# A change to a kernel

A Trainium2 kernel in Tile. Each change is traced through the code before it is run; then its result is given, and at the end why.

## The inputs

From the reference program:

~~~python
D_MODEL = 1024
BATCH = 1
SEQ = 1024
DEPTH = 2
DEC_BATCH = 8
DEC_SEQ = 1
PAST_LEN = 1024
PAGE_SIZE = 128
N_EVEN = (DEPTH + 1) // 2
N_ODD = DEPTH // 2
CHUNK = 128
A_WIDTH = D_MODEL
A_GROUPS = 4
B_WIDTH = D_MODEL
CONV_WIDTH = 31
MLA_HEADS = 8
Q_LORA = D_MODEL // 2
KV_LORA = D_MODEL // 4
QK_NOPE = 128
QK_ROPE = 64
V_HEAD = 128
ROPE_THETA = 10000.0
ATTN_SCALE = (QK_NOPE + QK_ROPE) ** -0.5
FFN_HIDDEN = ((8 * D_MODEL // 3 + 255) // 256) * 256
EPS = 1e-6
kernel_name = "hybrid_gmlp_conformer_mla_decode_step"
~~~

The reference program's inputs, by name, type and shape:

~~~text
x_prompt: float32 [1, 1024, 1024]
x_sample: float32 [8, 1, 1024]
cache_ckv: float32 [1, 80, 128, 256]
cache_kpe: float32 [1, 80, 128, 64]
page_table: int32 [8, 8]
state_conv: float32 [1, 8, 30, 1024]
norm_mix: float32 [2, 1024]
norm_ffn: float32 [2, 1024]
norm_final: float32 [1024]
w_in_ab: float32 [1, 1024, 4096]
gmlp_ln_g: float32 [1, 1024]
gmlp_ln_b: float32 [1, 1024]
w_spatial: float32 [1, 4, 128, 128]
b_spatial: float32 [1, 4, 128]
conv_w: float32 [1, 31, 1024]
conv_b: float32 [1, 1024]
conv_ln_g: float32 [1, 1024]
conv_ln_b: float32 [1, 1024]
w_out_ab: float32 [1, 2048, 1024]
w_in_c: float32 [1, 1024, 832]
q_norm: float32 [1, 512]
kv_norm: float32 [1, 256]
w_uq: float32 [1, 512, 1536]
w_uk: float32 [1, 256, 8, 128]
w_uv: float32 [1, 256, 8, 128]
w_out_c: float32 [1, 1024, 1024]
w_gate: float32 [2, 1024, 2816]
w_up: float32 [2, 1024, 2816]
w_down: float32 [2, 2816, 1024]
~~~

## The kernel

This version passes the check below. Parts that the changes do not touch are left out, as marked.

~~~python
from contextlib import ExitStack
import numpy as np
import concourse.bass as bass
import concourse.tile as tile
from concourse import mybir
from concourse.masks import make_identity
from concourse._compat import with_exitstack
F32 = mybir.dt.float32
F32R = mybir.dt.float32r
BF16 = mybir.dt.bfloat16
I32 = mybir.dt.int32
AF = mybir.ActivationFunctionType
ALU = mybir.AluOpType
AX = mybir.AxisListType
P = 128
D = 1024
KT = D // P
SEQ = 1024
NB = 8
T = SEQ + NB
CH = [(0, 384), (384, 384), (768, 264)]
FT = 22
GROUPS = [2, 4, 4, 4, 4, 4]
HEADS = 8
TAPS = 31
EPS = 1e-6
NTMP = 7
NVB = 10
NTB = 4
SCALE = 192.0 ** -0.5
NEG = -1.0e30
UNITS = []
for _m in range(8):
    UNITS += [("zb", _m), ("zg", _m)]
for _q in range(4):
    UNITS += [("zv", _q, 0), ("zv", _q, 1)]
UNITS += [("zu", _m) for _m in range(8)]
UNITS += [("oa", _m) for _m in range(8)]
UNITS += [("ob", _m) for _m in range(8)]
def _ffn_units(layer):
    j = 0
    for g in GROUPS:
        for i in range(j, j + g):
            UNITS.append(("fg", layer, i))
            UNITS.append(("fu", layer, i))
        if g == 4:
            for q in range(4):
                UNITS.append(("fd", layer, j, g, q))
        else:
            for q in range(2):
                UNITS.append(("fd", layer, j, g, q))
        j += g
_ffn_units(0)
UNITS += [("cq", _m) for _m in range(4)] + [("kpe", 0), ("ckv", 0), ("ckv", 1)]
UNITS += [("uq", _i) for _i in (4, 5, 0, 1, 2, 3)]
UNITS += [("uk", 0), ("uv", 0), ("uk", 1), ("uv", 1)]
UNITS += [("oc", _g, _q) for _g in range(2) for _q in range(4)]
_ffn_units(1)
UIDX = {u: i for i, u in enumerate(UNITS)}
VC = {}
# ... lines 61 to 65 left out
NV = _n
@with_exitstack
def hybrid_step(ctx: ExitStack, tc: tile.TileContext,
# ... lines 69 to 72 left out
    PSUM = bass.MemoryType.PSUM
    ACT, DVE, PE, POOL = nc.scalar, nc.vector, nc.tensor, nc.gpsimd
    const = ctx.enter_context(tc.tile_pool(name="const", bufs=1))
    o_s = const.tile([P, HEADS, NB], F32, name="o_s")
    actp = ctx.enter_context(tc.tile_pool(name="actp", bufs=1))
    wp = ctx.enter_context(tc.tile_pool(name="wp", bufs=1))
    ident = const.tile([P, P], F32, name="ident")
    make_identity(nc, ident)
    ones = const.tile([P, P], F32, name="ones")
    nc.gpsimd.memset(ones, 1.0)
    eps_t = const.tile([P, 1], F32, name="eps_t")
    nc.gpsimd.memset(eps_t, EPS)
    vec = const.tile([P, NV], F32, name="vec")
    nc.gpsimd.dma_start(vec, vecs)
    def col(name, k):
        return vec[:, VC[name] + k: VC[name] + k + 1]
    acts = {}
    def open_act_b():
        acts["pool"] = tc.alloc_tile_pool(name="actb", bufs=1, side="right", reuse_waits="tile")
        acts["hib"] = acts["pool"].tile([P, 4, T], F32R, name="act_hib")
        acts["lob"] = acts["pool"].tile([P, 4, T], F32R, name="act_lob")
    acts["hia"] = actp.tile([P, 4, T], F32R, name="act_hia")
    acts["loa"] = actp.tile([P, 4, T], F32R, name="act_loa")
    open_act_b()
    def ah(k, a, e):
        return acts["hia"][:, k, a:e] if k < 4 else acts["hib"][:, k - 4, a:e]
    def al(k, a, e):
        return acts["loa"][:, k, a:e] if k < 4 else acts["lob"][:, k - 4, a:e]
    WR, WS = 2, 4
    wstate = {"dma": 0, "split": 0}
    wraw, wtiles = {}, {}
    def w_dma():
        i = wstate["dma"]
        if i >= len(UNITS):
            return
        t = wp.tile([P, 1024], F32, tag="wraw", name="wraw", bufs=WR)
        nc.sync.dma_start(t, W[i])
        wraw[i] = t
        wstate["dma"] += 1
    def w_next():
        i = wstate["split"]
        if i >= len(UNITS):
            return
        while wstate["dma"] <= i:
            w_dma()
        raw = wraw.pop(i)
        hi = wp.tile([P, 1024], F32R, tag="whi", name="whi", bufs=WS)
        lo = wp.tile([P, 1024], F32R, tag="wlo", name="wlo", bufs=WS)
# ... lines 121 to 125 left out
    def unit(u):
        i = UIDX[u]
        assert i in wtiles, (u, i, wstate)
        return wtiles[i]
    def unit_done(u):
        del wtiles[UIDX[u]]
        w_next()
    class Env:
        pass
    env = Env()
    def mm3(ps, wh, wl, ah, al, first, last):
        PE.matmul(ps, wh, ah, start=first, stop=False, skip_group_check=True)
        PE.matmul(ps, wh, al, start=False, stop=False, skip_group_check=True)
        PE.matmul(ps, wl, ah, start=False, stop=last, skip_group_check=True)
    def split(dst_hi, dst_lo, src):
        ACT.copy(dst_hi, src)
        DVE.tensor_tensor(dst_lo, src, dst_hi.bitcast(F32), ALU.subtract)
    def mmtile(shape=None, dt=F32):
        return env.psum.tile(shape or [P, 512], dt, tag="mm", name="mm", bufs=env.nmm)
    def auxtile():
        return env.psum.tile([P, 512], F32, tag="aux", name="aux", bufs=env.naux)
    def tmp():
        return env.tmp.tile([P, 512], F32, tag="t", name="t", bufs=env.ntmp)
    def acctile():
        return env.tmp.tile([P, 384], F32, tag="acc", name="acc", bufs=2)
    def small():
        return env.tmp.tile([P, 4], F32, tag="sm", name="sm", bufs=2)
    def sumsq(srcs, n):
        acc = acctile()
        for i, s in enumerate(srcs):
            if i == 0:
                ACT.activation(acc[:, :n], s, AF.Square)
            else:
                t = tmp()
                ACT.activation(t[:, :n], s, AF.Square)
                DVE.tensor_tensor(acc[:, :n], acc[:, :n], t[:, :n], ALU.add)
        return acc
    def rstd_rows(acc, n, width):
        blocks = [(b, min(P, n - b * P)) for b in range((n + P - 1) // P)]
        pst = auxtile()
        for b, w in blocks:
            PE.matmul(pst[:w, b:b + 1], acc[:, b * P:b * P + w], ones[:, 0:1], start=True, stop=True)
        r = small()
        full = len([1 for b, w in blocks if w == P])
        ACT.activation(r[:, :full], pst[:, :full], AF.Sqrt, bias=eps_t, scale=1.0 / width)
        if full < len(blocks):
            w = blocks[-1][1]
            ACT.activation(r[:w, full:full + 1], pst[:w, full:full + 1], AF.Sqrt, bias=eps_t[:w], scale=1.0 / width)
        DVE.reciprocal(r[:, :full], r[:, :full])
        if full < len(blocks):
            DVE.reciprocal(r[:w, full:full + 1], r[:w, full:full + 1])
        dg = tmp()
        for b, w in blocks:
            DVE.tensor_scalar(dg[:w, b * P:b * P + w], ident[:w, :w], r[:w, b:b + 1], None, ALU.mult)
        prs = auxtile()
        for b, w in blocks:
            PE.matmul(prs[:, b * P:b * P + w], ones[:w, :], dg[:w, b * P:b * P + w], start=True, stop=True)
        return prs
    def rms_to_act(xap, c, gname):
        c0, n = CH[c]
        acc = sumsq([xap(k, c0, n) for k in range(KT)], n)
        prs = rstd_rows(acc, n, D)
        for k in range(KT):
            t = tmp()
            DVE.scalar_tensor_tensor(t[:, :n], xap(k, c0, n), col(gname, k), prs[:, :n], ALU.mult, ALU.mult)
            split(ah(k, c0, c0 + n), al(k, c0, c0 + n), t[:, :n])
    def gemm_act(u, c, ps):
        wh, wl = unit(u)
        c0, n = CH[c]
        for k in range(KT):
            mm3(ps[:, :n], wh[:, k * P:(k + 1) * P], wl[:, k * P:(k + 1) * P],
                ah(k, c0, c0 + n), al(k, c0, c0 + n), k == 0, k == KT - 1)
    def blocks_act(us, evac, chunk_outer, pump=None, after=None):
        if chunk_outer:
            for c in range(3):
                for u in us:
# ... lines 202 to 204 left out
                    if pump:
                        pump()
                    if c == 2:
                        unit_done(u)
                if after:
                    after(c)
        else:
            for u in us:
                for c in range(3):
                    ps = mmtile()
                    gemm_act(u, c, ps)
                    evac(u, c, ps)
                    if pump:
                        pump()
                unit_done(u)
    env.nmm, env.naux, env.ntmp = 6, 2, NTMP
    env.psum = ctx.enter_context(tc.tile_pool(name="psum", bufs=1, space=PSUM))
    env.tmp = ctx.enter_context(tc.tile_pool(name="tmp", bufs=1))
    x_spill = tc.dram_tile([KT, P, T], F32, name="x_spill")
    qn_spill = tc.dram_tile([HEADS, P, SEQ], F32, name="qn_spill")
    qp_spill = tc.dram_tile([2, 2, P, T], F32, name="qp_spill")
    xstack = ExitStack()
    xpool = xstack.enter_context(tc.tile_pool(name="xpool", bufs=1, reuse_waits="tile"))
    XT = xpool.tile([P, KT, T], F32, name="XT")
    def xap(k, c0, n):
        return XT[:, k, c0:c0 + n]
    for c0, n in CH:
        for k in range(KT):
            nc.sync.dma_start(XT[:, k, c0:c0 + n], xT[k][:, c0:c0 + n])
        if c0 == 0:
            for _ in range(WR):
                w_dma()
    with ExitStack() as ph:
        p1 = ph.enter_context(tc.tile_pool(name="p1", bufs=1, reuse_waits="tile"))
        def cacc():
            return p1.tile([P, SEQ], F32, tag="cacc", name="cacc", bufs=2)
        G = p1.tile([P, KT, 30 + T], F32, name="G")
        cw = p1.tile([P, KT, TAPS], F32, name="cw")
        nc.gpsimd.dma_start(cw, convw.rearrange("p (k t) -> p k t", t=TAPS))
        wsT = p1.tile([P, 4, P], F32, name="wsT")
        nc.gpsimd.dma_start(wsT, wst)
        bsB = p1.tile([P, 4, P], F32, name="bsB")
        nc.gpsimd.dma_start(bsB, bsp.rearrange("o (g i) -> o g i", i=P).broadcast_to([P, 4, P]))
        w00B = p1.tile([NB, 4], F32, name="w00B")
# ... lines 249 to 253 left out
        w8 = p1.tile([NB, 4, NB], F32, name="w8")
        for g in range(4):
            DVE.tensor_scalar(w8[:, g, :], ident[:NB, :NB], w00B[:, g:g + 1], None, ALU.mult)
        conv_ops = []
        def conv_pair(i0):
            accs = [cacc(), cacc()]
            def first(i, a):
                DVE.tensor_scalar(a, G[:, i, 0:SEQ], cw[:, i, 0:1], col("cb", i), ALU.mult, ALU.add)
            def tap(i, a, k):
                out = a if k < TAPS - 1 else G[:, i, 30:30 + SEQ]
                DVE.scalar_tensor_tensor(out, G[:, i, k:k + SEQ], cw[:, i, k:k + 1], a, ALU.mult, ALU.add)
            def tail(i):
                nc.gpsimd.dma_start(o_conv[:, i, :], G[:, i, SEQ:SEQ + 30])
            for j in range(2):
                yield lambda j=j: tail(i0 + j)
            for j in range(2):
                yield lambda j=j: first(i0 + j, accs[j])
            for k in range(1, TAPS):
                for j in range(2):
                    yield lambda j=j, k=k: tap(i0 + j, accs[j], k)
        active = []
        PUMP = [0.0]
        def pump(rate=2.2):
            PUMP[0] += rate
            while PUMP[0] >= 1.0:
                PUMP[0] -= 1.0
                while active:
                    if isinstance(active[0], int):
                        active[0] = conv_pair(active[0])
                    f = next(active[0], None)
                    if f is None:
                        active.pop(0)
                        continue
                    f()
                    break
        def pair(m, c):
            c0, n = CH[c]
            pb, pg = mmtile(), mmtile()
            gemm_act(("zg", m), c, pg)
            sg = tmp()
            ACT.activation(sg[:, :n], pg[:, :n], AF.Sigmoid)
            gemm_act(("zb", m), c, pb)
            DVE.tensor_tensor(G[:, m, 30 + c0:30 + c0 + n], pb[:, :n], sg[:, :n], ALU.mult)
            pump(4.0)
        def pair_done(m):
            unit_done(("zb", m))
            unit_done(("zg", m))
            if m % 2 == 1:
                active.append(m - 1)
        for c in range(3):
            rms_to_act(xap, c, "nm0")
# ... lines 305 to 315 left out
        for h in range(4):
            st = tmp()
            sv = st[:, :2 * NB * TAPS].rearrange("p (k b t) -> p k b t", k=2, b=NB)
            nc.gpsimd.dma_start(sv, state[:, 2 * h:2 * h + 2])
            DVE.tensor_copy(sv[:, :, :, TAPS - 1], G[:, 2 * h:2 * h + 2, 30 + SEQ:30 + T])
            nc.gpsimd.dma_start(o_convs[:, 2 * h:2 * h + 2], sv)
            pr = tmp()
            pv = pr[:, :2 * NB * TAPS].rearrange("p (k b t) -> p k b t", k=2, b=NB)
            for k in range(2):
                kk = 2 * h + k
                DVE.tensor_tensor(pv[:, k], sv[:, k], cw[:, kk:kk + 1, :].broadcast_to([P, NB, TAPS]), ALU.mult)
            rd = p1.tile([P, 2, NB], F32, tag="rd", name="rd", bufs=1)
            DVE.tensor_reduce(rd, pv, AX.X, ALU.add)
            for k in range(2):
                kk = 2 * h + k
                DVE.tensor_scalar(G[:, kk, 30 + SEQ:30 + T], rd[:, k, :], col("cb", kk), None, ALU.add)
        NTOK = 9
        vsum = p1.tile([P, NTOK, 4], F32, name="vsum")
        vss2 = [tmp(), tmp()]
        def vss(a, e):
            return vss2[a // 512][:NB, a % 512:a % 512 + e - a]
        vst = p1.tile([P, 3, NTOK], F32, name="vst")
        for q in range(4):
            u0, u1 = ("zv", q, 0), ("zv", q, 1)
            for n in range(NTOK):
                w = P if n < 8 else NB
                ps = mmtile()
                for k in range(KT):
# ... lines 344 to 346 left out
                    r = slice(kk * 256, kk * 256 + 256)
                    PE.matmul(ps[:w, :256], vah, wh[:, r], start=k == 0, stop=False, skip_group_check=True)
                    PE.matmul(ps[:w, :256], vah, wl[:, r], start=False, stop=False, skip_group_check=True)
                    PE.matmul(ps[:w, :256], val, wh[:, r], start=False, stop=k == KT - 1, skip_group_check=True)
                if n < 8:
                    ACT.activation(XT[:, 2 * q:2 * q + 2, n * P:(n + 1) * P],
# ... lines 353 to 360 left out
        vsq = p1.tile([NB, 2], F32, name="vsq")
        for n in range(NTOK):
# ... lines 363 to 365 left out
            jk = env.tmp.tile([P, D], BF16, tag="t", name="t", bufs=env.ntmp)
# ... lines 367 to 393 left out
        def gate(m, c):
# ... lines 395 to 397 left out
            if c == 0:
                Tb = p1.tile([P, P], F32, tag="Tb", name="Tb", bufs=4)
# ... lines 400 to 418 left out
        def evac_u(u, c, ps):
            c0, n = CH[c]
            ut = tmp()
            ACT.activation(ut[:, :n], ps[:, :n], AF.Gelu_apprx_tanh)
            utiles[(u[1], c)] = ut
            pending.append((u[1], c))
            if len(pending) > 2:
                gate(*pending.pop(0))
        pending = []
        def after_u(c):
            while pending:
                gate(*pending.pop(0))
            c0, n = CH[c]
            for m in range(8):
                split(ah(m, c0, c0 + n), al(m, c0, c0 + n), XT[:, m, c0:c0 + n])
                nc.gpsimd.dma_start(XT[:, m, c0:c0 + n], xT[m][:, c0:c0 + n])
# ... lines 435 to 438 left out
        def add_x(m, c, ps):
            c0, n = CH[c]
            DVE.tensor_tensor(XT[:, m, c0:c0 + n], ps[:, :n], XT[:, m, c0:c0 + n], ALU.add)
        blocks_act([("oa", m) for m in range(4)], lambda u, c, ps: add_x(u[1], c, ps), True, pump)
        def after_oa(c):
            if c == 0:
                while active:
                    pump(4.0)
            ln_conv(c)
# ... lines 448 to 469 left out
    def ffn(layer, final):
        with ExitStack() as ph:
            NS = 5
            p2 = ph.enter_context(tc.tile_pool(name="p2", bufs=1, reuse_waits="tile"))
            hid = {}
            def hidden(j, c):
                c0, n = CH[c]
                if j not in hid:
                    hid[j] = (p2.tile([P, T], F32R, tag="hh", name="hh", bufs=NS),
                              p2.tile([P, T], F32R, tag="hl", name="hl", bufs=NS))
                pg, pu = mmtile(), mmtile()
                gemm_act(("fg", layer, j), c, pg)
                sg = tmp()
                ACT.activation(sg[:, :n], pg[:, :n], AF.Silu)
                gemm_act(("fu", layer, j), c, pu)
                DVE.tensor_tensor(sg[:, :n], pu[:, :n], sg[:, :n], ALU.mult)
                split(hid[j][0][:, c0:c0 + n], hid[j][1][:, c0:c0 + n], sg[:, :n])
# ... lines 487 to 505 left out
                def down(u, c):
                    wh, wl = unit(u)
                    c0, n = CH[c]
                    for mi in range(mq):
                        m = u[4] * mq + mi
                        ps = mmtile()
                        for i, j in enumerate(js):
                            o = (i * mq + mi) * P
                            mm3(ps[:, :n], wh[:, o:o + P], wl[:, o:o + P],
                                hid[j][0][:, c0:c0 + n], hid[j][1][:, c0:c0 + n], i == 0, i == len(js) - 1)
                        DVE.tensor_tensor(XT[:, m, c0:c0 + n], ps[:, :n], XT[:, m, c0:c0 + n], ALU.add)
# ... lines 517 to 547 left out
    mp = mstack.enter_context(tc.tile_pool(name="mp", bufs=1, reuse_waits="tile"))
    kv_hi = mp.tile([P, 2, T], F32R, name="kv_hi")
    kv_lo = mp.tile([P, 2, T], F32R, name="kv_lo")
    KD = mp.tile([P, SEQ], F32R, name="KD")
    KL = mp.tile([64, SEQ], F32R, name="KL")
    qs_n = mp.tile([P, HEADS, NB], F32, name="qs_n")
    qs_p = mp.tile([64, HEADS, NB], F32, name="qs_p")
    kvs = mp.tile([P, 2, NB], F32, name="kvs")
    kps = mp.tile([64, NB], F32, name="kps")
    dmask = mp.tile([P, P], F32, name="dmask")
# ... lines 558 to 560 left out
    with ExitStack() as ph:
        pj = ph.enter_context(tc.tile_pool(name="pj", bufs=1, reuse_waits="tile"))
        CZ = {}
        def cz(kind, k):
            if (kind, k) not in CZ:
                CZ[kind, k] = pj.tile([P, T], F32, tag="cz", name="cz", bufs=4)
            return CZ[kind, k]
        cq_hi = pj.tile([P, 4, T], F32R, name="cq_hi")
        cq_lo = pj.tile([P, 4, T], F32R, name="cq_lo")
        def table(i, c):
            c0, n = CH[c]
            t = pj.tile([P, 384], F32, tag="tab", name="tab", bufs=3)
            nc.gpsimd.dma_start(t[:, :n], tabs[i][:, c0:c0 + n])
            return t
# ... lines 575 to 593 left out
        def norm_cq(c):
            c0, n = CH[c]
            srcs = [cz("q", k)[:, c0:c0 + n] for k in range(4)]
            prs = rstd_rows(sumsq(srcs, n), n, 512)
            for k in range(4):
                DVE.scalar_tensor_tensor(srcs[k], srcs[k], col("qn", k), prs[:, :n], ALU.mult, ALU.mult)
                split(cq_hi[:, k, c0:c0 + n], cq_lo[:, k, c0:c0 + n], srcs[k])
        def norm_ckv(c):
            c0, n = CH[c]
            srcs = [cz("k", k)[:, c0:c0 + n] for k in range(2)]
            prs = rstd_rows(sumsq(srcs, n), n, 256)
            for k in range(2):
                DVE.scalar_tensor_tensor(srcs[k], srcs[k], col("kvn", k), prs[:, :n], ALU.mult, ALU.mult)
                split(kv_hi[:, k, c0:c0 + n], kv_lo[:, k, c0:c0 + n], srcs[k])
                nc.gpsimd.dma_start(o_ckv[k][:, c0:c0 + n], srcs[k])
            if c == 2:
                for k in range(2):
                    DVE.tensor_copy(kvs[:, k, :], cz("k", k)[:, SEQ:T])
# ... lines 612 to 615 left out
        for i in (4, 5, 0, 1, 2, 3):
            wh, wl = unit(("uq", i))
            for c in range(3):
                c0, n = CH[c]
                npr = min(n, SEQ - c0)
                pss = []
                for mi in range(2):
                    ps = mmtile()
                    for k in range(4):
                        o = (mi * 4 + k) * P
                        mm3(ps[:, :n], wh[:, o:o + P], wl[:, o:o + P],
                            cq_hi[:, k, c0:c0 + n], cq_lo[:, k, c0:c0 + n], k == 0, k == 3)
                    pss.append(ps)
                if i < 4:
                    for mi in range(2):
# ... lines 631 to 636 left out
                else:
# ... lines 638 to 648 left out
                    for half, o in ((0, o1), (1, o2)):
                        nc.gpsimd.dma_start(qp_spill[hg, half][:, c0:c0 + n], o[:, :n])
                        if c == 2:
                            nc.gpsimd.dma_start(qs_p[32 * half:32 * half + 32, 4 * hg:4 * hg + 4, :],
                                                qp_spill[hg, half][:, SEQ:T].rearrange("(h i) b -> i h b", i=32))
            unit_done(("uq", i))
    acts["pool"].release()
    with ExitStack() as ph:
        pa = ph.enter_context(tc.tile_pool(name="pa", bufs=1, reuse_waits="tile"))
        pr_ = ph.enter_context(tc.tile_pool(name="par", bufs=1, side="right", reuse_waits="tile"))
        def sample_attention():
            sp = pa
            idx = sp.tile([P, 64], I32, name="idx")
            nc.gpsimd.dma_start(idx, page.broadcast_to([P, 64]))
            pgf, pi = tmp(), tmp()
            DVE.tensor_copy(pgf[:, :64], idx)
            nc.gpsimd.dma_start(pi[:, :1], pidx)
            DVE.tensor_scalar(pgf[:, :64], pgf[:, :64], 128.0, pi[:, :1], ALU.mult, ALU.add)
            DVE.tensor_copy(idx, pgf[:, :64])
            ql = sp.tile([P, 2, 88], F32, name="ql")
            qp = sp.tile([64, 88], F32, name="qp")
# ... lines 670 to 673 left out
            def gather(table, width, b, pg):
                t = sp.tile([P, width], F32, tag="kt", name="kt", bufs=8)
                nc.gpsimd.indirect_dma_start(
                    out=t, out_offset=None, in_=table,
                    in_offset=bass.IndirectOffsetOnAxis(ap=idx[:, b * 8 + pg:b * 8 + pg + 1], axis=0))
                return t
            def keys(r, pg):
                return [gather(cacheK, 384, 4 * r + jb, pg) for jb in range(4)]
            def latents(r, pg):
                return [gather(cacheN, 256, 4 * r + jb, pg) for jb in range(4)]
            yield
            for g in range(4):
                uk = tmp()
                nc.sync.dma_start(uk, wukT[g])
                for hh in range(2):
                    h = 2 * g + hh
                    for kt in range(2):
                        ps = auxtile()
                        o = hh * 256 + kt * P
                        PE.matmul(ps[:, :NB], uk[:, o:o + P], qs_n[:, h, :], start=True, stop=True)
                        DVE.tensor_copy(qlv[:, kt, :, h], ps[:, :NB])
                if g % 2:
                    yield
            cn8 = sp.tile([NB, 256], F32, name="cn8")
            for kt in range(2):
                ps = auxtile()
                PE.transpose(ps[:NB, :P], kvs[:, kt, :], ident)
                DVE.tensor_copy(cn8[:, kt * P:(kt + 1) * P], ps[:NB, :P])
            olT = sp.tile([P, 2, HEADS, NB], F32, name="olT")
            nxt = keys(0, 0)
            yield
            for r in range(2):
                pr = [tmp(), tmp()]
                for pg in range(8):
                    cur = nxt
                    nxt = keys(r, pg + 1) if pg < 7 else latents(r, 0)
                    s = auxtile()
                    for jb in range(4):
                        b = 4 * r + jb
                        kt_ = cur[jb]
                        o = s[32 * jb:32 * jb + 32, :P]
                        tp = (0, 32 * jb)
                        PE.matmul(o, ql[:, 0, 8 * b:8 * b + 32], kt_[:, 0:P], start=True, stop=False, tile_position=tp)
                        PE.matmul(o, ql[:, 1, 8 * b:8 * b + 32], kt_[:, P:2 * P], start=False, stop=False,
                                  tile_position=tp)
                        PE.matmul(o, qp[:, 8 * b:8 * b + 32], kt_[:64, 2 * P:3 * P], start=False, stop=True,
                                  tile_position=tp)
                    DVE.tensor_copy(pr[pg // 4][:, (pg % 4) * P:(pg % 4 + 1) * P], s[:, :P])
                    yield
                snew = auxtile()
                for jb in range(4):
                    b = 4 * r + jb
                    o = snew[32 * jb:32 * jb + 32, 0:1]
                    tp = (0, 32 * jb)
                    PE.matmul(o, ql[:, 0, 8 * b:8 * b + 32], kvs[:, 0, b:b + 1], start=True, stop=False,
                              tile_position=tp)
                    PE.matmul(o, ql[:, 1, 8 * b:8 * b + 32], kvs[:, 1, b:b + 1], start=False, stop=False,
                              tile_position=tp)
                    PE.matmul(o, qp[:, 8 * b:8 * b + 32], kps[:, b:b + 1], start=False, stop=True, tile_position=tp)
                sn = sp.tile([P, 1], F32, tag="sn", name="sn", bufs=2)
                DVE.tensor_copy(sn, snew[:, 0:1])
                mx = sp.tile([P, 4], F32, tag="smx", name="smx", bufs=2)
                for i in range(2):
                    DVE.tensor_reduce(mx[:, i:i + 1], pr[i], AX.X, ALU.max)
                DVE.tensor_tensor(mx[:, 0:1], mx[:, 0:1], mx[:, 1:2], ALU.max)
                DVE.tensor_tensor(mx[:, 0:1], mx[:, 0:1], sn, ALU.max)
                DVE.tensor_scalar(mx[:, 0:1], mx[:, 0:1], -SCALE, None, ALU.mult)
                for i in range(2):
                    ACT.activation(pr[i], pr[i], AF.Exp, bias=mx[:, 0:1], scale=SCALE, accum_out=mx[:, 2 + i:3 + i])
                ACT.activation(sn, sn, AF.Exp, bias=mx[:, 0:1], scale=SCALE)
                sm = mx[:, 2:3]
                DVE.tensor_tensor(sm, sm, mx[:, 3:4], ALU.add)
                DVE.tensor_tensor(sm, sm, sn, ALU.add)
                DVE.reciprocal(sm, sm)
                for i in range(2):
                    DVE.tensor_scalar(pr[i], pr[i], sm, None, ALU.mult)
                DVE.tensor_scalar(sn, sn, sm, None, ALU.mult)
                yield
                ols = sp.tile([P, 256], F32, tag="ols", name="ols", bufs=1)
                for pg in range(9):
                    ps = auxtile()
                    pq = sp.tile([P, P], F32, tag="pq", name="pq", bufs=2)
                    if pg < 8:
                        cur = nxt
                        nxt = latents(r, pg + 1) if pg < 7 else (keys(r + 1, 0) if r == 0 else None)
                        PE.transpose(ps[:, :P], pr[pg // 4][:, (pg % 4) * P:(pg % 4 + 1) * P], ident)
                        ACT.copy(pq, ps[:, :P])
                    else:
                        cur = []
                        for jb in range(4):
                            t = sp.tile([1, 256], F32, tag="cn", name="cn", bufs=1)
                            nc.gpsimd.dma_start(t, cn8[4 * r + jb:4 * r + jb + 1, :])
                            cur.append(t)
                        PE.transpose(ps[:1, :P], sn, ident)
                        ACT.copy(pq[:1, :], ps[:1, :P])
                    np_ = P if pg < 8 else 1
                    ol = auxtile()
                    for jb in range(4):
                        PE.matmul(ol[32 * jb:32 * jb + 32, :256], pq[:np_, 32 * jb:32 * jb + 32], cur[jb],
                                  start=True, stop=True, tile_position=(0, 32 * jb))
                    if pg == 0:
                        DVE.tensor_copy(ols, ol[:, :256])
                    else:
                        DVE.tensor_tensor(ols, ols, ol[:, :256], ALU.add)
                    yield
                ps = auxtile()
                for kt in range(2):
                    PE.transpose(ps[:, kt * P:(kt + 1) * P], ols[:, kt * P:(kt + 1) * P], ident)
                for kt in range(2):
                    DVE.tensor_copy(
                        olT[:, kt, :, 4 * r:4 * r + 4],
                        ps[:, kt * P:(kt + 1) * P].rearrange("p (b x) -> p x b", x=32)[:, 0:HEADS, :])
                yield
            for g in range(4):
                uv = tmp()
                nc.sync.dma_start(uv, uvraw[g])
                for hh in range(2):
                    h = 2 * g + hh
                    ps = auxtile()
                    for kt in range(2):
                        o = kt * 256 + hh * P
                        PE.matmul(ps[:, :NB], uv[:, o:o + P], olT[:, kt, h, :], start=kt == 0, stop=kt == 1)
                    DVE.tensor_copy(o_s[:, h, :], ps[:, :NB])
                    if h >= 4:
                        split(acts["hia"][:, h - 4, SEQ:T], acts["loa"][:, h - 4, SEQ:T], o_s[:, h, :])
                if g % 2:
                    yield
        sample = sample_attention()
        KQ = {}
        V = {}
        CP = [(0, 384), (384, 384), (768, 256)]
        def prep_v(hp):
            wh, wl = unit(("uv", hp // 2))
            for t_ in range(8):
                ps = mmtile()
                for k in range(2):
                    r = slice(k * 512 + (hp % 2) * 256, k * 512 + (hp % 2) * 256 + 256)
                    kh = kv_hi[:, k, t_ * P:(t_ + 1) * P]
                    kl = kv_lo[:, k, t_ * P:(t_ + 1) * P]
                    PE.matmul(ps[:, :256], kh, wh[:, r], start=k == 0, stop=False, skip_group_check=True)
                    PE.matmul(ps[:, :256], kh, wl[:, r], start=False, stop=False, skip_group_check=True)
                    PE.matmul(ps[:, :256], kl, wh[:, r], start=False, stop=k == 1, skip_group_check=True)
                vh = pr_.tile([P, 256], F32R, tag="vh", name="vh", bufs=NVB)
                vl = pr_.tile([P, 256], F32R, tag="vl", name="vl", bufs=NVB)
                split(vh, vl, ps[:, :256])
                V[(hp, t_)] = (vh, vl)
        def prep_k(h, half):
            wh, wl = unit(("uk", h // 4))
            c0, n = 512 * half, 512
            ps = mmtile()
            for k in range(2):
                o = k * 512 + (h % 4) * P
                mm3(ps[:, :n], wh[:, o:o + P], wl[:, o:o + P], kv_hi[:, k, c0:c0 + n], kv_lo[:, k, c0:c0 + n],
                    k == 0, k == 1)
            kh = pa.tile([P, 512], F32R, tag="kh", name="kh", bufs=3)
            kl = pa.tile([P, 512], F32R, tag="kl", name="kl", bufs=3)
            split(kh, kl, ps)
            KQ[("k", h, half)] = (kh, kl)
        def prep_q(h, c):
            c0, n = CP[c]
            qr = tmp()
            nc.sync.dma_start(qr[:, :n], qn_spill[h][:, c0:c0 + n])
            qh = pa.tile([P, 384], F32R, tag="qh", name="qh", bufs=3)
            qlo = pa.tile([P, 384], F32R, tag="ql_", name="ql_", bufs=3)
            split(qh[:, :n], qlo[:, :n], qr[:, :n])
            pr = tmp()
            for half in range(2):
                nc.sync.dma_start(pr[64 * half:64 * half + 64, :n],
                                  qp_spill[h // 4][:, 32 * (h % 4):32 * (h % 4) + 32, c0:c0 + n])
            QS = pa.tile([P, 384], F32R, tag="qs", name="qs", bufs=3)
            ACT.copy(QS[:, :n], pr[:, :n])
            DVE.tensor_tensor(QS[64:, :n], pr[64:, :n], QS[64:, :n].bitcast(F32), ALU.subtract)
            KQ[("q", h, c)] = (qh, qlo, QS)
        def scores(h, c):
            c0, n = CP[c]
            qh, qlo, QS = KQ.pop(("q", h, c))
            out = []
            for i in range(c0 // P, (c0 + n) // P):
                nk = (i + 1) * P
                r = slice(i * P - c0, i * P - c0 + P)
                pieces = [(a, min(nk, a + 512)) for a in range(0, nk, 512)]
                st = pa.tile([P, 4], F32, tag="st", name="st", bufs=6)
                pss, prs = [], []
                for pi, (a, e) in enumerate(pieces):
                    kh, kl = KQ[("k", h, pi)]
                    w = e - a
                    s = mmtile()
                    o = s[:, :w]
                    PE.matmul(o, qh[:, r], kh[:, :w], start=True, stop=False, skip_group_check=True)
                    PE.matmul(o, qh[:, r], kl[:, :w], start=False, stop=False, skip_group_check=True)
                    PE.matmul(o, qlo[:, r], kh[:, :w], start=False, stop=False, skip_group_check=True)
                    PE.matmul(o, QS[:, r], KD[:, a:e], start=False, stop=False, skip_group_check=True)
                    PE.matmul(o, QS[:64, r], KL[:, a:e], start=False, stop=True, skip_group_check=True)
                    if e == nk:
                        DVE.tensor_tensor(s[:, w - P:w], s[:, w - P:w], dmask, ALU.add)
                    DVE.tensor_reduce(st[:, pi:pi + 1], o, AX.X, ALU.max)
                    pss.append(o)
                if len(pieces) == 2:
                    DVE.tensor_tensor(st[:, 0:1], st[:, 0:1], st[:, 1:2], ALU.max)
                DVE.tensor_scalar(st[:, 0:1], st[:, 0:1], -SCALE, None, ALU.mult)
                for pi, o in enumerate(pss):
                    p = pa.tile([P, 512], F32, tag="pr", name="pr", bufs=8)
                    w = pieces[pi][1] - pieces[pi][0]
                    ACT.activation(p[:, :w], o, AF.Exp, bias=st[:, 0:1], scale=SCALE, accum_out=st[:, 2 + pi:3 + pi])
                    prs.append(p)
                if len(pieces) == 2:
                    DVE.tensor_tensor(st[:, 2:3], st[:, 2:3], st[:, 3:4], ALU.add)
                DVE.reciprocal(st[:, 2:3], st[:, 2:3])
                for pi, p in enumerate(prs):
                    w = pieces[pi][1] - pieces[pi][0]
                    DVE.tensor_scalar(p[:, :w], p[:, :w], st[:, 2:3], None, ALU.mult)
                out.append(prs)
            return out
        def values(h, c, prs):
            c0, n = CP[c]
            q0 = c0 // P
            nq = n // P
            nj = (c0 + n) // P
            ops = mmtile()
            for j in range(nj):
                f = max(0, j - q0)
                pt = auxtile()
                for i in range(f, nq):
                    PE.transpose(pt[:, i * P:(i + 1) * P], prs[i][j // 4][:, (j % 4) * P:(j % 4 + 1) * P], ident)
                th = pr_.tile([P, 384], F32R, tag="th", name="th", bufs=NTB)
                tl = pr_.tile([P, 384], F32R, tag="tl", name="tl", bufs=NTB)
                split(th[:, f * P:n], tl[:, f * P:n], pt[:, f * P:n])
                vh, vl = V[(h // 2, j)]
                vr = slice((h % 2) * P, (h % 2) * P + P)
                o = ops[:, f * P:n]
                PE.matmul(o, vh[:, vr], th[:, f * P:n], start=j == 0, stop=False, skip_group_check=True)
                PE.matmul(o, vh[:, vr], tl[:, f * P:n], start=False, stop=False, skip_group_check=True)
                PE.matmul(o, vl[:, vr], th[:, f * P:n], start=False, stop=j == nj - 1, skip_group_check=True)
            split(ah(h % 4, c0, c0 + n), al(h % 4, c0, c0 + n), ops[:, :n])
        def out_proj_half():
            for q in range(4):
                wh, wl = unit(("oc", 0, q))
                for c in range(3):
                    c0, n = CP[c]
                    for mi in range(2):
                        m = 2 * q + mi
                        xr = tmp()
                        nc.sync.dma_start(xr[:, :n], x_spill[m][:, c0:c0 + n])
                        ps = mmtile()
                        for k in range(4):
                            o = k * 256 + mi * P
                            mm3(ps[:, :n], wh[:, o:o + P], wl[:, o:o + P], ah(k, c0, c0 + n), al(k, c0, c0 + n),
                                k == 0, k == 3)
                        DVE.tensor_tensor(xr[:, :n], ps[:, :n], xr[:, :n], ALU.add)
                        nc.gpsimd.dma_start(x_spill[m][:, c0:c0 + n], xr[:, :n])
                unit_done(("oc", 0, q))
        steps = [(h, c) for h in range(HEADS) for c in range(3)]
        prev = None
        for si, (h, c) in enumerate(steps):
            if c < 2:
                prep_k(h, c)
            prep_q(h, c)
            cur = (h, c, scores(h, c))
            if prev is not None:
                values(*prev)
                if prev[:2] == (3, 2):
                    out_proj_half()
            if c == 0 and h % 2 == 0:
                prep_v(h // 2)
                if h % 4 == 2:
                    unit_done(("uv", h // 4))
            if c == 1 and h % 4 == 3:
                unit_done(("uk", h // 4))
            prev = cur
            if si >= 1:
                for _ in range(2):
                    next(sample, None)
        values(*prev)
        for _ in sample:
            pass
    mstack.close()
    open_act_b()
    xstack = ExitStack()
    xpool = xstack.enter_context(tc.tile_pool(name="xpool", bufs=1, reuse_waits="tile"))
    XT = xpool.tile([P, KT, T], F32, name="XT")
    for c0, n in CH:
        for k in range(KT):
            nc.gpsimd.dma_start(XT[:, k, c0:c0 + n], x_spill[k][:, c0:c0 + n])
    raws = {}
    for c in range(3):
        c0, n = CH[c]
        for q in range(4):
            wh, wl = unit(("oc", 1, q))
            if c == 2:
                raw = wp.tile([P, 1024], F32, tag="wraw", name="wraw", bufs=WR)
                nc.sync.dma_start(raw, W[UIDX[("oc", 0, q)]])
            for mi in range(2):
                m = 2 * q + mi
                ps = mmtile()
                for k in range(4):
                    o = k * 256 + mi * P
                    mm3(ps[:, :n], wh[:, o:o + P], wl[:, o:o + P], ah(k, c0, c0 + n), al(k, c0, c0 + n),
                        k == 0, k == 3 and c < 2)
                if c == 2:
                    for k in range(4):
                        o = k * 256 + mi * P
                        PE.matmul(ps[:, SEQ - c0:n], raw[:, o:o + P], o_s[:, k, :], start=False, stop=k == 3,
                                  skip_group_check=True)
                DVE.tensor_tensor(XT[:, m, c0:c0 + n], ps[:, :n], XT[:, m, c0:c0 + n], ALU.add)
            if c == 2:
                unit_done(("oc", 1, q))
        rms_to_act(xap, c, "nf1")
    ffn(1, True)
    xstack.close()
    acts["pool"].release()
_OUTS = [("y", (KT, P, T)), ("ckv", (2, P, T)), ("kpe", (64, T)), ("conv", (P, KT, 30)),
         ("convs", (P, KT, NB, TAPS)), ("v", (NB, D))]
def _unit_array(u, w):
    def cols(a, c0, n):
        k = a.shape[0] // P
        return a.reshape(k, P, a.shape[1])[:, :, c0:c0 + n].transpose(1, 0, 2).reshape(P, k * n)
# ... lines 990 to 1007 left out
        _, layer, j0, g, q = u
# ... lines 1009 to 1017 left out
    if kind == "uq":
        a = w["uq"].reshape(512, HEADS, 192)
        tiles = []
        for mi in range(2):
            if u[1] < 4:
                tiles.append(cols(a[:, 2 * u[1] + mi, :128], 0, P))
            else:
                h0 = 4 * (u[1] - 4)
                o = 128 + 32 * mi
                tiles.append(cols(a[:, h0:h0 + 4, o:o + 32].reshape(512, P), 0, P))
        return np.concatenate(tiles, axis=1)
    if kind == "uk":
        return cols(w["uk"][:, 4 * u[1]:4 * u[1] + 4].reshape(256, 512), 0, 512)
    if kind == "uv":
        return cols(w["uv"][:, 4 * u[1]:4 * u[1] + 4].reshape(256, 512), 0, 512)
    if kind == "oc":
        return cols(w["outc"][512 * u[1]:512 * u[1] + 512], 256 * u[2], 256)
    raise ValueError(u)
def _tables():
    half = 32
    inv = np.power(np.float32(10000.0), -np.arange(half, dtype=np.float32) / np.float32(half)).astype(np.float32)
    pos = np.concatenate([np.arange(SEQ), np.full(NB, SEQ)]).astype(np.float32)
    ang = inv[:, None] * pos[None, :]
    c, s = np.cos(ang), np.sin(ang)
    return np.stack([np.concatenate([c, c, -s, s]), np.concatenate([c] * 4), np.concatenate([s] * 4)]).astype(np.float32)
def kernel(**inputs):
# ... lines 1044 to 1046 left out
    w = {"in": a["w_in_ab"][0], "out": a["w_out_ab"][0], "gate": a["w_gate"], "up": a["w_up"], "down": a["w_down"],
         "inc": a["w_in_c"][0], "uq": a["w_uq"][0], "uk": a["w_uk"][0], "uv": a["w_uv"][0], "outc": a["w_out_c"][0]}
    wall = np.stack([_unit_array(u, w) for u in UNITS])
    x = np.concatenate([a["x_prompt"][0], a["x_sample"][:, 0]], axis=0)
    xT = np.ascontiguousarray(x.T).reshape(KT, P, T)
    def fm(v):
        return v.reshape(-1, P).T
# ... lines 1054 to 1064 left out
    wukT = np.stack([wuk[:, 2 * g:2 * g + 2].transpose(2, 1, 0).reshape(P, 512) for g in range(4)])
    uvraw = np.stack([w["uv"][:, 2 * g:2 * g + 2].reshape(2, P, 256).transpose(1, 0, 2).reshape(P, 512)
                      for g in range(4)])
    npool = a["cache_ckv"].shape[1]
# ... lines 1069 to 1076 left out
    ins = dict(xT=xT, W=wall, vecs=vecs, convw=convw, wst=wst, bsp=bsp, w00=w00, gbrow=gbrow, state=state,
               tabs=_tables(), ropes=np.zeros((1, 1), np.float32), wukT=wukT, uvraw=uvraw, cacheK=cacheK,
               cacheN=cacheN, page=page, pidx=pidx)
    nc = _bacc.Bacc("TRN2", target_bir_lowering=False, num_devices=1)
    arrays, args = {}, []
    for name, v in ins.items():
        v = np.ascontiguousarray(v)
        arrays[f"in_{name}"] = v
        args.append(nc.dram_tensor(f"in_{name}", v.shape, mybir.dt.from_np(v.dtype), kind="ExternalInput").ap())
    for name, shape in _OUTS:
        args.append(nc.dram_tensor(f"out_{name}", shape, F32, kind="ExternalOutput").ap())
# ... lines 1088 to 1102 left out
~~~

## The check

Each version is built for the chip and then run in the instruction-level simulator with its race detector on. The run must end, and the outputs must be finite and agree with the reference within bounds. A version can fail by a data race, a semaphore race, a deadlock, NaN or inf, wrong values, a read of memory that it has not written, or a refusal by the build. The simulator fills memory that was never written with NaN and refuses most reads of bytes that still belong to an earlier tile. Tile gives a tile its slot at its first write; tiles of one tag take their slots in the order in which the code first writes them, while other ready work may be reordered; a deadlock over slots is found when the kernel is built.

## Change 1, to the kernel above

~~~diff
--- before.py
+++ after.py
@@ -25,6 +25,9 @@
 TAPS = 31
 EPS = 1e-6
 NTMP = 7
+NMM = 4
+NPR = 7
+LAT = 2
 NVB = 10
 NTB = 4
 SCALE = 192.0 ** -0.5
@@ -217,7 +220,7 @@
                     if pump:
                         pump()
                 unit_done(u)
-    env.nmm, env.naux, env.ntmp = 6, 2, NTMP
+    env.nmm, env.naux, env.ntmp = NMM, 8 - NMM, NTMP
     env.psum = ctx.enter_context(tc.tile_pool(name="psum", bufs=1, space=PSUM))
     env.tmp = ctx.enter_context(tc.tile_pool(name="tmp", bufs=1))
     x_spill = tc.dram_tile([KT, P, T], F32, name="x_spill")
@@ -752,7 +755,7 @@
                 ols = sp.tile([P, 256], F32, tag="ols", name="ols", bufs=1)
                 for pg in range(9):
                     ps = auxtile()
-                    pq = sp.tile([P, P], F32, tag="pq", name="pq", bufs=2)
+                    pq = sp.tile([P, P], F32, tag="pq", name="pq", bufs=1)
                     if pg < 8:
                         cur = nxt
                         nxt = latents(r, pg + 1) if pg < 7 else (keys(r + 1, 0) if r == 0 else None)
@@ -817,6 +820,7 @@
                 vl = pr_.tile([P, 256], F32R, tag="vl", name="vl", bufs=NVB)
                 split(vh, vl, ps[:, :256])
                 V[(hp, t_)] = (vh, vl)
+                yield
         def prep_k(h, half):
             wh, wl = unit(("uk", h // 4))
             c0, n = 512 * half, 512
@@ -844,10 +848,9 @@
             ACT.copy(QS[:, :n], pr[:, :n])
             DVE.tensor_tensor(QS[64:, :n], pr[64:, :n], QS[64:, :n].bitcast(F32), ALU.subtract)
             KQ[("q", h, c)] = (qh, qlo, QS)
-        def scores(h, c):
+        def scores(h, c, out):
             c0, n = CP[c]
             qh, qlo, QS = KQ.pop(("q", h, c))
-            out = []
             for i in range(c0 // P, (c0 + n) // P):
                 nk = (i + 1) * P
                 r = slice(i * P - c0, i * P - c0 + P)
@@ -868,42 +871,54 @@
                         DVE.tensor_tensor(s[:, w - P:w], s[:, w - P:w], dmask, ALU.add)
                     DVE.tensor_reduce(st[:, pi:pi + 1], o, AX.X, ALU.max)
                     pss.append(o)
+                    if e < nk:
+                        yield
                 if len(pieces) == 2:
                     DVE.tensor_tensor(st[:, 0:1], st[:, 0:1], st[:, 1:2], ALU.max)
                 DVE.tensor_scalar(st[:, 0:1], st[:, 0:1], -SCALE, None, ALU.mult)
                 for pi, o in enumerate(pss):
-                    p = pa.tile([P, 512], F32, tag="pr", name="pr", bufs=8)
+                    p = pa.tile([P, 512], F32, tag="pr", name="pr", bufs=NPR)
                     w = pieces[pi][1] - pieces[pi][0]
                     ACT.activation(p[:, :w], o, AF.Exp, bias=st[:, 0:1], scale=SCALE, accum_out=st[:, 2 + pi:3 + pi])
                     prs.append(p)
                 if len(pieces) == 2:
                     DVE.tensor_tensor(st[:, 2:3], st[:, 2:3], st[:, 3:4], ALU.add)
                 DVE.reciprocal(st[:, 2:3], st[:, 2:3])
-                for pi, p in enumerate(prs):
-                    w = pieces[pi][1] - pieces[pi][0]
-                    DVE.tensor_scalar(p[:, :w], p[:, :w], st[:, 2:3], None, ALU.mult)
-                out.append(prs)
-            return out
+                dg = pa.tile([P, P], F32, tag="dg", name="dg", bufs=4)
+                DVE.tensor_scalar(dg, ident, st[:, 2:3], None, ALU.mult)
+                out.append((prs, dg))
+                yield
         def values(h, c, prs):
             c0, n = CP[c]
             q0 = c0 // P
             nq = n // P
             nj = (c0 + n) // P
             ops = mmtile()
-            for j in range(nj):
+            tt = {}
+            def transposed(j):
                 f = max(0, j - q0)
                 pt = auxtile()
                 for i in range(f, nq):
-                    PE.transpose(pt[:, i * P:(i + 1) * P], prs[i][j // 4][:, (j % 4) * P:(j % 4 + 1) * P], ident)
+                    PE.matmul(pt[:, i * P:(i + 1) * P], prs[i][0][j // 4][:, (j % 4) * P:(j % 4 + 1) * P], prs[i][1],
+                              start=True, stop=True)
                 th = pr_.tile([P, 384], F32R, tag="th", name="th", bufs=NTB)
                 tl = pr_.tile([P, 384], F32R, tag="tl", name="tl", bufs=NTB)
                 split(th[:, f * P:n], tl[:, f * P:n], pt[:, f * P:n])
+                tt[j] = (th, tl, f)
+            def product(j):
+                th, tl, f = tt.pop(j)
                 vh, vl = V[(h // 2, j)]
                 vr = slice((h % 2) * P, (h % 2) * P + P)
                 o = ops[:, f * P:n]
                 PE.matmul(o, vh[:, vr], th[:, f * P:n], start=j == 0, stop=False, skip_group_check=True)
                 PE.matmul(o, vh[:, vr], tl[:, f * P:n], start=False, stop=False, skip_group_check=True)
                 PE.matmul(o, vl[:, vr], th[:, f * P:n], start=False, stop=j == nj - 1, skip_group_check=True)
+            for j in range(nj + LAT):
+                if j < nj:
+                    transposed(j)
+                if j >= LAT:
+                    product(j - LAT)
+                yield
             split(ah(h % 4, c0, c0 + n), al(h % 4, c0, c0 + n), ops[:, :n])
         def out_proj_half():
             for q in range(4):
@@ -922,30 +937,55 @@
                         DVE.tensor_tensor(xr[:, :n], ps[:, :n], xr[:, :n], ALU.add)
                         nc.gpsimd.dma_start(x_spill[m][:, c0:c0 + n], xr[:, :n])
                 unit_done(("oc", 0, q))
+        def prep_v_gen(hp):
+            for _ in prep_v(hp):
+                yield
+            if hp % 2:
+                unit_done(("uv", hp // 2))
+        def weave(gens):
+            lists = [(g, n) for g, n in gens if g is not None]
+            done = [0] * len(lists)
+            live = [True] * len(lists)
+            while any(live):
+                i = min((k for k in range(len(lists)) if live[k]), key=lambda k: (done[k] + 0.5) / lists[k][1])
+                done[i] += 1
+                if next(lists[i][0], "end") == "end":
+                    live[i] = False
+        def samples(n):
+            for _ in range(n):
+                if next(sample, "end") == "end":
+                    return
+                yield
+        NS_ = {0: 3, 1: 5, 2: 4}
         steps = [(h, c) for h in range(HEADS) for c in range(3)]
         prev = None
+        prep_k(0, 0)
+        prep_q(0, 0)
         for si, (h, c) in enumerate(steps):
-            if c < 2:
-                prep_k(h, c)
-            prep_q(h, c)
-            cur = (h, c, scores(h, c))
+            out = []
+            gens = [(scores(h, c, out), NS_[c])]
             if prev is not None:
-                values(*prev)
-                if prev[:2] == (3, 2):
-                    out_proj_half()
+                gens.append((values(*prev), (3, 6, 8)[prev[1]] + LAT))
+            if c == 1 and h % 2 == 0:
+                gens.append((vgen, 5))
+            if si >= 1:
+                gens.append((samples(2), 2))
+            weave(gens)
+            if prev is not None and prev[:2] == (3, 2):
+                out_proj_half()
+            if si + 1 < len(steps):
+                h1, c1 = steps[si + 1]
+                if c1 < 2:
+                    prep_k(h1, c1)
+                    if c1 == 1 and h1 % 4 == 3:
+                        unit_done(("uk", h1 // 4))
+                prep_q(h1, c1)
             if c == 0 and h % 2 == 0:
-                prep_v(h // 2)
-                if h % 4 == 2:
-                    unit_done(("uv", h // 4))
-            if c == 1 and h % 4 == 3:
-                unit_done(("uk", h // 4))
-            prev = cur
-            if si >= 1:
-                for _ in range(2):
-                    next(sample, None)
-        values(*prev)
-        for _ in sample:
-            pass
+                vgen = prep_v_gen(h // 2)
+                for _ in range(3):
+                    next(vgen)
+            prev = (h, c, out)
+        weave([(values(*prev), 10), (samples(100), 20)])
     mstack.close()
     open_act_b()
     xstack = ExitStack()
~~~

### Trace

1. Hunks in order.
   - Constants `NMM=4`, `NPR=7`, `LAT=2`.
   - PSUM tags: `mm` goes 6 to 4 banks, `aux` 2 to 4, still 8 in all.
   - `pq` goes from 2 slots to 1.
   - `prep_v` yields after each of its 8 tiles.
   - `scores` becomes a generator filling `out`. Tag `pr` goes 8 to 7, and the in-place scaling gives way to `dg` (`[P, P]`, 4 slots).
   - `values` becomes a generator; `PE.transpose` becomes a matmul against `dg`, and products trail by `LAT`.
   - New `weave`, `samples` and `prep_v_gen`. `prep_k` and `prep_q` move to the end of the previous step, and the `uk`/`uv` `unit_done` calls move.

2. Is the new matmul the same mathematics? The stationary operand is `prs[i][0][j // 4]`, [query, key]; the moving one is `dg`, [query, query]. The Trainium skill's TensorE page gives lhsT.T @ rhs, so out[key, q] = p[q, key] * dg[q, q]. `DVE.tensor_scalar(dg, ident, st[:, 2:3], ...)` puts the reciprocal sum on the diagonal after `DVE.reciprocal`, so the result is normalised and transposed. Both operands are F32 in SBUF and the output is fp32 in PSUM, which is legal. Off-diagonal products are zero times finite exponentials.

3. Does it read unwritten columns of `p`? Row block i has nk = (q0+i+1)*128, and the loop takes i >= j - q0, so column block j lies below nk. For c=1, i=3, j=3: nk=512, one piece, columns 384:512, written. For i=4, j=4: piece 1 has w=128, column block 0, written. The split reads `pt[:, f * P:n]`, exactly the blocks i=f..nq-1. Each start clears bits, not data, and the neighbouring blocks are already finished.

4. Can `pr` with 7 slots lock? Tiles per step: c=0 has 3 (Z0..Z2), c=1 has 1+2+2=5 (A0..A4), c=2 has 4 (B0..B3). Taken first-in first-out:
   - A4 needs Z0, last read at `transposed(0)`. In the c=1 weave the scores run at .1,.3,.5,.7,.9 and values at .1,.3,.5,.7,.9, scores winning ties, so 4 values trips precede the last scores trip.
   - At c=2, B0 and B1 need Z1 and Z2, freed in the previous weave. B2 and B3 need A0 and A1, last read at `transposed(3)`. They are written in scores trip 4, key .875; values has weight 6+2=8, keys .0625 to .8125, so 7 trips (j=0..6) come first.
   - Next head, c=0: Z0'..Z2' need A2..A4, whose values are complete.
   Code order itself is therefore feasible. The older code had 5+4=9 live against 8 and leaned on reordering; this no longer does.

5. `dg`, 4 slots, tiles per step 3,3,2. At c=1, the second tile needs z0 (last read at j=0); scores trip 3 at .5 follows two values trips. The third needs z1 (j=1), 4 trips done. At c=2, b1 needs a0 (j=3), 7 trips done. At the next c=0, the third tile needs b0, last read at j=6; scores trip 3 is at .833, and values with weight 10 has finished keys .05 to .75, which is j=0..7. It closes.

6. `mm` with 4 banks: `ops` is first written at `product(0)` and lives to the final split. `scores` holds at most two pieces across `if e < nk: yield`. `prep_v` holds one inside a trip. The total is 4, and none of these waits on a fifth. `pair` and `uq` hold two. Any holding inside the omitted `gate`, `evac_c` and `ln_conv` lines is not visible. `aux` only grew.

7. `th`/`tl`, 4 slots: `transposed(j)` precedes `product(j-2)`, so 3 are live. The last trips j=nj and nj+1 run only products, so `tt` empties and `stop=j == nj - 1` is reached before the final split.

8. Are the V tiles there in time? After step (h,0), with h even, three `next(vgen)` calls make V for t=0..2. Step (h,1) runs `values(h,0)`, which needs nj=3: exactly those. The weave drains the remaining 5, and step (h,2) needs 6. New V tiles for the next pair come after the weave holding `values(h+1,2)`, so 10 slots suffice.

9. K and Q: `prep_k(0,0)` and `prep_q(0,0)` precede the loop. Step 0 ends with `prep_k(0,1)`, before the first nk above 512 at c=1. `kh` has 3 slots: `prep_k(h+1,0)` needs (h-1,1) gone, `prep_k(h+1,1)` needs (h,0) gone, and both have their last `scores` behind them. `KQ.pop(("q", h, c))` finds the previous step's entry.

10. Weights: `uv` 0 is done after hp=1 in step (2,1), and `uk` 0 after `prep_k(3,1)`. These bring in oc(0,0) and oc(0,1) before `out_proj_half` at step (4,0); its four completions bring oc(0,2), oc(0,3), oc(1,0), oc(1,1). `uv` 1 at (6,1) and `uk` 1 before (7,1) bring oc(1,2) and oc(1,3). All four oc(1,q) exist for the last projection.

11. Does `out_proj_half` see the right activations? `values(3,2)` finishes in the weave of (4,0), the projection follows, and `values(4,0)` overwrites `hia` only in (4,1). Sample splits touch columns SEQ:T, which that projection does not read.

12. `pq` with one slot: its matmuls precede the next page's copy in code order. The `cn` tag has four tiles on one slot; tile 1 waits on matmul jb=0, which depends on `pq`, `ps` and `ol` but not on tile 1. The smaller `pq` adds no edge back to `cn`.

13. Generators: plain yields give None, never "end". `samples(2)` over 23 steps and the final `samples(100)` drain the sample generator (44 yields visible). `vgen` is bound before every use.

14. Space: `pr` gives back 2048 bytes per partition, `pq` 512, and `dg` takes 4*512=2048. The sum shrinks.

15. Weighing: no certain or possible fault remains in the printed lines. The riskiest new access is the read of `prs[i][0]` and `dg` under the reduced `pr` slots, closed by the weave order in step 4 and `(3, 6, 8)[prev[1]] + LAT`. The residual risk is the omitted early phases under 4 `mm` banks. The forecast is that the version will pass.

Verdict before the run: it passes the check (chance of passing: 86 in 100).

### Result

The version passed the check.

## Why change 1 passed

A near version deadlocked:

~~~text
DeadlockException: Deadlock detected!
Tile whi_14845 (needed by I-14847, InstTensorCopy from kernel.py::124) is waiting for a slot of tag 'whi' (without tag= or offset=, a tile's tag is its name) of pool 'wp' (bufs=4); all of that tag's slots are held by whi_13321, whi_13425, whi_13529, whi_13633.
Tile wraw_14849 (needed by I-14850, InstDMACopy from kernel.py::112) is waiting for a slot of tag 'wraw' (without tag= or offset=, a tile's tag is its name) of pool 'wp' (bufs=2); all of that tag's slots are held by wraw_13533, wraw_13637.
[cut]
~~~

From that version to this one:

~~~diff
--- before.py
+++ after.py
@@ -967,6 +967,6 @@
             if prev is not None:
                 gens.append((values(*prev), (3, 6, 8)[prev[1]] + LAT))
-            if c == 0 and h % 2 == 0:
-                weave([(prep_v_gen(h // 2), 8)])
+            if c == 1 and h % 2 == 0:
+                gens.append((vgen, 5))
             if si >= 1:
                 gens.append((samples(2), 2))
@@ -981,4 +981,8 @@
                         unit_done(("uk", h1 // 4))
                 prep_q(h1, c1)
+            if c == 0 and h % 2 == 0:
+                vgen = prep_v_gen(h // 2)
+                for _ in range(3):
+                    next(vgen)
             prev = (h, c, out)
         weave([(values(*prev), 10), (samples(100), 20)])
~~~

The tightest place is the `vh`/`vl` pair with `NVB = 10`. A head pair holds 8 V tiles, so only two slots are spare when the next pair starts. Its third tile needs the slot of `V[(hp-1, 0)]`, last read by `values(h-1, 2)`, which runs in the weave of step (h, 0) for even h.

Here that weave ends before `vgen = prep_v_gen(h // 2)` and its three `next(vgen)` calls. The other five tiles come in step (h, 1), before `values(h, 1)` needs six.

The near version ran `weave([(prep_v_gen(h // 2), 8)])` while `values(*prev)` was only a generator not yet started. At h=2 the third `split(vh, vl, ...)` needs a slot that only those later reads free. Likely the `ps` tiles of t=2..5 then fill the four `mm` slots, so `ops` of `values(1, 2)` cannot get one, and the cycle closes. The code and the slot rule decide this: tiles of one tag are first written in code order.

The printed message names `whi` and `wraw`, not `vh` or `mm`. That is likely a consequence: `unit_done(("uv", 0))` calls `w_next`, whose new `whi` waits for a weight tile that the stalled V matmuls still read. The cut hides the rest. The original kernel called `prep_v` after `values(*prev)`.

On a chip. No chip run of this version is shown, and a pass in the simulator leaves that open.

The trace in hindsight. Step 8 decided it: new V tiles "come after the weave holding `values(h+1,2)`, so 10 slots suffice". Step 6 supplies the matching count for `mm`: one `ops`, two score pieces, one `prep_v` tile, four in all. The slot walks of steps 4 and 5, the 44 printed sample yields of step 13 and the space figures of step 14 recount the same. Step 15 ranked the `pr` slots as riskiest; the near run shows trouble where V preparation moves. Steps 6 and 15 left the omitted `gate`, `evac_c` and `ln_conv` open under four `mm` banks; the pass settles that they cause no deadlock. Step 13 also counted only visible yields.

To carry over. When producers and consumers become generators woven together, find for each tag the first tile that must reuse a slot, and check that the last reader of that slot's old tile is actually run, not merely created, before it; count also the PSUM tiles that stalled producers hold meanwhile.
